# A change to a kernel

A Trainium2 kernel in Tile. Each change is traced through the code before it is run; then its result is given, and at the end why.

## The inputs

From the reference program:

~~~python
D_MODEL = 1024
BATCH = 1
SEQ = 256
DEPTH = 1
MIX_WIDTH = D_MODEL
S5_WIDTH = D_MODEL // 4
S5_GROUP_DIM = 16
S5_GROUPS = S5_WIDTH // S5_GROUP_DIM
S5_STATE = 64
SSD_INNER = MIX_WIDTH - S5_WIDTH
SSD_HEAD_DIM = 64
SSD_HEADS = SSD_INNER // SSD_HEAD_DIM
SSD_GROUPS = 4
SSD_HPG = SSD_HEADS // SSD_GROUPS
SSD_STATE = 128
SSD_CONV = 4
SSD_CHUNK = 128
SSD_CONV_DIM = SSD_INNER + 2 * SSD_GROUPS * SSD_STATE
IN_COLS = S5_WIDTH + SSD_INNER + SSD_CONV_DIM + SSD_HEADS
MEM_LEN = 256
XA_HEADS = 4
XA_HEAD_DIM = D_MODEL // XA_HEADS
D_FF = 256 * ((8 * D_MODEL // 3 + 255) // 256)
FFN_CONV = 3
NORM_EPS = 1e-6
DEPTH_2 = 2
N_MIXERS = 3
ROPE_THETA = 500000.0
BLOCK = 128
NEG_INF = -1e30
SWA_HEADS = 16
SWA_KV_HEADS = 4
SWA_HEAD_DIM = D_MODEL // SWA_HEADS
SWA_GROUP = SWA_HEADS // SWA_KV_HEADS
SWA_WINDOW = 128
SWA_ROT = SWA_HEAD_DIM // 4
RWKV_HEAD_DIM = 64
RWKV_HEADS = D_MODEL // RWKV_HEAD_DIM
RWKV_DECAY_LORA = 64
RWKV_A_LORA = 64
RWKV_GATE_LORA = 160
def setup_inputs(seed=0):
    out = dict(first_inputs(seed))
    for name, value in second_inputs(seed + 1).items():
        if name != "x":
            out[name + "_2"] = value
    return out
def setup_inputs(seed=0):
    import zlib
    import numpy as np
    out = dict(_drawn_inputs(seed))
    spreads = {}
    factors = {'s5_lambda_re': 200.0,
     's5_lambda_im': 3.067,
     's5_log_dt': 3.193,
     's5_b_re': 4.183,
     's5_b_im': 4.206,
     's5_c_re': 4.318,
     's5_c_im': 4.279,
     'ssd_conv_b': 3.603,
     'ssd_d': 4.634,
     'ssd_norm_w': 2.705,
     'xa_norm_w': 8.0,
     'mem_norm_w': 8.0,
     'ffn_norm_w': 3.228,
     'ffn_conv_b': 8.0,
     'swa_q_gain_2': 7.111,
     'swa_k_gain_2': 7.47,
     'swa_sinks_2': 8.0,
     'rwkv_w1_2': 4.171,
     'rwkv_w2_2': 4.148,
     'rwkv_lnx_b_2': 24.393,
     'ffn_conv_b_2': 3.328,
     'rwkv_lnx_w_2': 3.202}
    for name, (base, spread) in spreads.items():
        noise = np.random.default_rng([zlib.crc32(name.encode()), seed]).standard_normal(out[name].shape)
        drawn = base * np.exp(spread * noise) if base else spread * noise
        out[name] = __import__('jax').numpy.asarray(drawn.astype(out[name].dtype))
    for name, factor in factors.items():
        out[name] = (out[name] * factor).astype(out[name].dtype)
    return out
~~~

## The kernel

This version passes the check below. Parts that the changes do not touch are left out, as marked.

~~~python
import math
from itertools import chain
from contextlib import ExitStack
import numpy as np
import concourse.bass as bass
import concourse.tile as tile
from concourse import mybir
F32 = mybir.dt.float32
FR = mybir.dt.float32r
I32 = mybir.dt.int32
AF = mybir.ActivationFunctionType
ALU = mybir.AluOpType
AX = mybir.AxisListType
PSUM = bass.MemoryType.PSUM
T = 256
D = 1024
KD = 8
# ... lines 18 to 23 left out
        self.at = {}
# ... lines 25 to 33 left out
        self.at[name] = pieces
# ... lines 35 to 59 left out
WL = layout()
# ... lines 61 to 63 left out
        self.at = {}
    def add(self, name, *shape):
        size = int(np.prod(shape))
        self.at[name] = (self.n, shape)
# ... lines 68 to 194 left out
    def put(arr, name, a, rows=128):
        o, shape = LAYOUTS[arr].at[name]
        par[arr][:rows, o:o + int(np.prod(shape))] = np.asarray(a).reshape(rows, -1)
    def p(name, a, rows=128):
        put(next(n for n in ("par0", "par", "parm", "pars", "para") if name in LAYOUTS[n].at), name, a, rows)
    def p2(name, a, rows=128):
# ... lines 201 to 276 left out
        self.k, self.n, self.pool, self.tiles = k, n, pool or k.sp, []
# ... lines 278 to 288 left out
class K:
    def __init__(self, ctx, tc, I, O, dbg=None):
        self.tc, self.nc, self.I, self.O = tc, tc.nc, I, O
# ... lines 292 to 300 left out
        self.ident = self.p("ident")
        self.ones = self.p("ones")
    def open_psum(self, acc, ps):
        self.psum = ExitStack()
        enter = lambda n, b: self.psum.enter_context(self.tc.tile_pool(name=n, bufs=b, space=PSUM, reuse_waits="tile"))
        self.pa, self.pm = enter("pa", acc), enter("pm", ps)
# ... lines 307 to 312 left out
        self.rings, self.more, self.piece, self.raws = [(self.wp, 2)], None, 0, 2
# ... lines 314 to 322 left out
        self.rings, self.more, self.piece = [(self.wp, 2)], None, 0
    def more_weights(self, pieces):
        self.less_weights()
        self.more = self.tc.tile_pool(name="wm", bufs=1, side="right", reuse_waits="tile")
# ... lines 327 to 330 left out
        self.rings, self.more, self.piece = self.rings[:1], None, 0
# ... lines 332 to 341 left out
    def acc(self, shape=(128, 512), name="acc"):
        return self.pa.tile(list(shape), F32, tag="acc", name=name)
    def ps(self, shape=(128, 512), name="ps"):
        return self.pm.tile(list(shape), F32, tag="ps", name=name)
    def raw_tile(self):
        return self.wp.tile([128, 8, CW], F32, tag="raw", name="raw", bufs=self.raws)
    def raw(self, i, kt, k0=0):
        t = self.raw_tile()
        self.nc.sync.dma_start(t[:, :kt], self.I["wall"][i, :, k0 * CW:(k0 + kt) * CW].rearrange("p (k c) -> p k c", c=CW))
        return t
    def load(self, i, kt, low=None, k0=0, whole=False):
        nc = self.nc
        wp, pieces = self.rings[0 if self.piece < 2 else 1]
        self.piece = (self.piece + 1) % sum(n for _, n in self.rings)
        low = low or (nc.vector, nc.vector)
        raw = self.raw(i, kt, k0)
        out = []
        for k in range(0, kt, 4):
# ... lines 360 to 362 left out
            nc.scalar.copy(wh[:, :n], raw[:, k:k + n])
# ... lines 364 to 368 left out
    def weights(self, name, c, low=None, after=()):
        with ExitStack() as es:
            for i in after:
                es.enter_context(self.tc.issue_after(i.ins))
            return [w for i, _, kt in WL.at[name][c] for w in self.load(i, kt, low)]
    def mm3(self, ps, a, b, start, stop, shared=False):
        mm = self.nc.tensor.matmul
        mm(ps, a[0], b[0], start=start, stop=False, skip_group_check=shared)
        mm(ps, a[1], b[0], start=False, stop=False, skip_group_check=shared)
        mm(ps, a[0], b[1], start=False, stop=stop, skip_group_check=shared)
    def gemm_fm(self, name, xk, evac, pair=False, chunks=None, psum=None, ws=None):
        psum = psum or self.acc
        given = ws
        for c in chunks or range(len(WL.at[name])):
            ws = given or self.weights(name, c)
            both = psum() if pair else None
            for m in range(2):
                ps = both[:, m * T:(m + 1) * T] if pair else psum((128, T))
                for k, (wh, wl) in enumerate(ws):
                    cols = slice(m * 128, m * 128 + 128)
# ... lines 389 to 391 left out
            if pair:
                evac(c, both.rearrange("p (m t) -> p m t", t=T))
    def whole_fm(self, ws, x, evac):
        ps = self.acc((128, 2, T))
# ... lines 396 to 400 left out
    def whole_tm(self, ws, x, evac):
        ps = self.acc((128, 2, CW))
# ... lines 403 to 407 left out
    def piece_of(self, name, c):
        i, _, kt = WL.at[name][c][0]
        return self.raw(i, kt)
    def gemm_late(self, name, xk, evac, early, low=(None,) * 4, after=(), pair=False):
        ws, ps = {}, {}
        def part(c, ks, m):
            cols = slice(m * 128, m * 128 + 128)
            for k in ks:
                self.mm3(ps[c][:, m], tuple(w[:, cols] for w in ws[c][k]), xk(k), m == k == 0, k == KD - 1, True)
        for c in range(len(WL.at[name])):
            if c % 3 == 0:
                some = range(c, min(c + 3, len(WL.at[name])))
                for i in some:
                    ws[i] = self.weights(name, i, low[i], after if i == 3 else ())
                    ps[i] = self.acc((128, 2, T))
                for k in range(early):
                    for i in some:
                        for m in range(2):
                            part(i, (k,), m)
            for m in range(2):
                part(c, range(early, KD), m)
# ... lines 429 to 433 left out
    def gemm_tm(self, name, xk, evac, chunks=None, low=None, ahead=True):
        chunks = list(chunks or range(len(WL.at[name])))
# ... lines 436 to 438 left out
        for c, after in zip(chunks, chunks[1:] + [None]):
# ... lines 440 to 444 left out
            if len(w) <= KD:
                ps = self.acc((128, 2, CW))
            for h in range(2):
                p = ps[:, h] if len(w) <= KD else self.acc((128, CW))
# ... lines 449 to 456 left out
    def rsqrt(self, v, name, pool=None, y=None):
        nc = self.nc
        sp = pool or self.sp
        shape = list(v.shape)
# ... lines 461 to 465 left out
        for _ in range(3):
# ... lines 467 to 470 left out
    def split(self, x, h, l, g=None):
        nc = self.nc
        if g is None:
            nc.scalar.copy(h, x)
# ... lines 475 to 484 left out
        ps = self.ps((128, 2), "tsum") if out is None else out
# ... lines 486 to 490 left out
    def rstd(self, sums, n=D, eps=EPS, name="rs"):
# ... lines 492 to 494 left out
    def across(self, rs, name="rb", pool=None, copy=None):
        nc = self.nc
        dg = self.sp.tile([128, 2, 128], F32, tag="dg", name="dg", bufs=1)
        for h in range(2):
            nc.vector.tensor_scalar(dg[:, h], self.ident, rs[:, h:h + 1], None, op0=ALU.mult)
        ps = self.ps((128, T), "bc")
        nc.tensor.matmul(ps, self.ones, dg.rearrange("p a b -> p (a b)"), start=True, stop=True)
        rb = (pool or self.sp).tile([128, T], F32, tag=name, name=name, bufs=1)
        (copy or nc.scalar.copy)(rb, ps)
# ... lines 504 to 507 left out
        def put(m, ps=None):
# ... lines 509 to 527 left out
        V = self.nc.vector
        ps = self.ps((128, 4), "tsum")
# ... lines 530 to 536 left out
PLAN = {
# ... lines 538 to 549 left out
    'pfirst': 3,
    'mlow': 117,
    'xm': (0, 0, 0, 0, 0),
    'xe': 6,
    'qe': 4,
    'pq': 7,
    'tl': 1,
    'st': (1, 1, 1, 3, 1, 1, 1, 1),
    'rbp': 1,
    'se': 6,
    'psw': [3, 5],
    'f0': 1,
    'f1': 2,
    'ml': (8, 4, 8, 4, 4, 4),
    'fs': (3, 7),
    'kn': 6,
# ... lines 566 to 572 stand in the diff
    'e': {
        'bk00': 1, 'bk11': 0, 'ec0': 1, 'es01': 0, 'es10': 0, 'gl': 0, 'h00': 0, 'h04': 0, 'h05': 0, 'h06': 0,
        'h22': 0, 'ha0': 0, 'i100': 0, 'iz14': 1, 'iz15': 0, 'iz16': 0, 'ld11': 1, 'mv2': 1, 'na0': 1, 'pT010': 0,
        'pT110': 0, 'pT111': 1, 'pT301': 1, 'pu0000': 0, 'pu1000': 0, 'pu1110': 0, 'q82': 1, 'qT1': 1, 'qe11': 0,
        'qe41': 1, 'rl1': 0, 'rl2': 0, 'rl3': 1, 'ro1': 0, 'ro2': 0, 's20': 1, 's24': 0, 'sk10': 1, 'sk11': 1,
        'sm110': 1, 'sp0000': 0, 'sp1001': 1, 'sp1010': 2, 'sp1101': 1, 'su0010': 0, 'su0011': 0, 'sy001': 1,
        'vh00': 0, 'vl00': 0, 'wo2': 1, 'wo3': 2, 'xp10': 0, 'xt3': 0,
    },
}
class Tiles:
    def __init__(self, t):
        self.t = t
    def __getitem__(self, at):
        at = list(at)
        if isinstance(at[1], slice):
            n = (at[1].start + 4) % KD
            at[1] = slice(n, n + at[1].stop - at[1].start)
# ... lines 590 to 592 left out
def ch(name, default, *options):
    return options[PLAN["e"].get(name, default)]
class Mixer(K):
    def fetch(self, t, src):
        src = src.rearrange("(h p) d -> p h d", p=128)
        for i in range(4):
            w = slice(256 * i, 256 * i + 256)
            self.nc.sync.dma_start(t[:, :, w], src[:, :, w])
    def token_rstd(self, t):
        sums = self.sp.tile([128, 2, 2], F32, tag="xpart", name="xpart")
        for i in range(2):
            for h in range(2):
                self.nc.scalar.activation(self.acc((128, 512), "junk"), t[:, h, 512 * i:512 * i + 512], AF.Square,
# ... lines 606 to 609 left out
    def to_fm(self, t, m, psum):
        ps = psum((128, 2, T), "tp")
        for i in range(2):
            for h in range(2):
                c = (m + i) * 128
                self.nc.tensor.transpose(ps[:, i, h * 128:h * 128 + 128], t[:, h, c:c + 128], self.ident)
        return ps
    def start(self, pool):
# ... lines 618 to 626 left out
        idle = self.acc((128, 256), "idle")
        fill = lambda: nc.tensor.matmul(idle, z[:, :128], z, start=True, stop=True)
        for _ in range(PLAN["f0"]):
            fill()
        for m in range(0, KD, 2):
            ps = self.to_fm(t, m, self.ps)
            for _ in range(PLAN["f1"]):
# ... lines 634 to 640 left out
        for m, ps in enumerate(pss):
            ch(f"xT{m}", 0, nc.vector.tensor_copy, nc.scalar.copy)(xT[:, 2 * m:2 * m + 2], ps)
        return xT, xs, rs, rb, ws
    def s5_params(self, pl, tp):
        nc, V, G = self.nc, self.nc.vector, self.nc.gpsimd
        n = [0]
        def tl(shape=(128, 8), dt=F32, pl=tp):
            n[0] += 1
            return pl.tile(list(shape), dt, tag=f"s5p{n[0]}", name=f"s5p{n[0]}")
# ... lines 650 to 665 left out
        V.scalar_tensor_tensor(mag, tn, 1.0, den, op0=ALU.add, op1=ALU.mult)
        V.scalar_tensor_tensor(mag1, tn, 2.0, den, op0=ALU.mult, op1=ALU.mult)
# ... lines 668 to 704 left out
        fr = fre[:, :, None].to_broadcast([128, 8, 32])
        fi = fim[:, :, None].to_broadcast([128, 8, 32])
# ... lines 707 to 714 left out
        def late():
            ps = self.ps((128, 4, 128), "tp")
            for j, bb in enumerate((bbr, bbi)):
                for q in range(2):
                    nc.tensor.transpose(ps[:, 2 * j + q], bb[:, 4 * q:4 * q + 4].rearrange("p a b -> p (a b)"), self.ident)
            nc.scalar.copy(bt.rearrange("p j q n -> p (j q) n"), ps)
            G.tensor_scalar(nci, self.p("s5_ci"), -1.0, None, op0=ALU.mult)
        return mag, cs, sn, bt, nci, late
    def s5_tables(self, pl, up, cs, sn):
        V, G = self.nc.vector, self.nc.gpsimd
        C = pl.tile([128, 8, T], F32, tag="s5C", name="s5C")
        S = pl.tile([128, 8, T], F32, tag="s5S", name="s5S")
# ... lines 727 to 729 left out
        G.memset(S[:, :, 0:1], 0.0)
        c, s = cs, sn
        n = 1
        while n < T:
            cb = c[:, :, None].to_broadcast([128, 8, n])
            sb = s[:, :, None].to_broadcast([128, 8, n])
            t = u[:, :, :n]
            E = V if n in PLAN["tv"] else G
            t2 = w[:, :, :n] if n in PLAN["tv"] else t
            G.tensor_mul(C[:, :, n:2 * n], C[:, :, 0:n], cb)
            G.tensor_mul(t, S[:, :, 0:n], sb)
            G.tensor_sub(C[:, :, n:2 * n], C[:, :, n:2 * n], t)
            E.tensor_mul(S[:, :, n:2 * n], S[:, :, 0:n], cb)
            E.tensor_mul(t2, C[:, :, 0:n], sb)
            E.tensor_add(S[:, :, n:2 * n], S[:, :, n:2 * n], t2)
# ... lines 745 to 752 left out
        return C, S
    def s5(self, pl, out, uT, prm, tabs, ws):
        nc, V, G = self.nc, self.nc.vector, self.nc.gpsimd
        mag, _, _, bt, nci, _ = prm
        C, S = tabs
        cr = self.p("s5_cr")
        d = self.p("s5_d")
        def tl(name, bufs=2):
            return pl.tile([128, T], F32, bufs=bufs, tag=name, name=name)
        for q in range(2):
            py = self.py[:, q]
            for j in range(4):
                t = 4 * q + j
                rows = slice(32 * j, 32 * j + 32)
                pb = self.ps((128, 2, T), "s5pb")
                for i in range(2):
                    nc.tensor.matmul(pb[:, i], bt[rows, i, q], uT[rows, q], start=True, stop=True,
                                     tile_position=(32 * j, 0))
                w = [tl(f"s5w{i}") for i in range(4)]
                V.tensor_mul(w[0], pb[:, 0], C[:, t])
                V.tensor_mul(w[1], pb[:, 1], S[:, t])
                V.tensor_mul(w[2], pb[:, 1], C[:, t])
                V.tensor_mul(w[3], pb[:, 0], S[:, t])
                ch(f"s0{t}", 0, G, V).tensor_add(w[0], w[0], w[1])
                ch(f"s2{t}", 0, G, V).tensor_sub(w[2], w[2], w[3])
                g = w[1], w[3]
                mb = mag[:, t:t + 1].to_broadcast([128, T])
# ... lines 780 to 782 left out
                ch(f"h0{t}", 0, V, G).tensor_mul(h[0], g[0], C[:, t])
                V.tensor_mul(h[1], g[1], S[:, t])
                ch(f"h2{t}", 0, G, V).tensor_mul(h[2], g[1], C[:, t])
                (V if PLAN["hv"] >> t & 1 else G).tensor_mul(h[3], g[0], S[:, t])
                ch(f"hs{t}", 0, V, G).tensor_sub(h[0], h[0], h[1])
                ch(f"ha{t}", 0, G, V).tensor_add(h[2], h[2], h[3])
# ... lines 789 to 800 left out
        for m in range(2):
            ps = self.ps((128, T), "glu")
            cols = slice(m * 128, m * 128 + 128)
# ... lines 804 to 811 left out
    def ssd_dt(self, pl, xT, rs):
        nc, V, G = self.nc, self.nc.vector, self.nc.gpsimd
        H = 12
        def tl(name, shape=(128, 2, H)):
            return pl.tile(list(shape), F32, tag=name, name=name)
        w = tl("wdt", (128, 8, H))
        G.tensor_mul(w, self.p("w_dt"), self.p("g_mix")[:, :, None].to_broadcast([128, 8, H]))
        ps = self.ps((128, 2, H), "pdt")
# ... lines 820 to 827 left out
        V.tensor_scalar(z, e, 2.0, None, op0=ALU.add)
# ... lines 829 to 837 left out
        V.scalar_tensor_tensor(dt, x, 0.0, s, op0=ALU.max, op1=ALU.add)
# ... lines 839 to 841 left out
        V.scalar_tensor_tensor(da, dt, -1.0, a[:, None, :].to_broadcast([128, 2, H]), op0=ALU.mult, op1=ALU.mult)
        ps = self.ps((128, 3, H), "pacs")
# ... lines 844 to 851 left out
    def ssd(self, pl, xbc, sz, dts, sq, out):
        nc, V, G = self.nc, self.nc.vector, self.nc.gpsimd
        mm = nc.tensor.matmul
# ... lines 855 to 858 left out
        X, B, C = ([at(f"{n}{i}") for i in range(k)] for n, k in (("X", 6), ("B", 4), ("C", 4)))
# ... lines 860 to 863 left out
        V.tensor_scalar(half, gain, 0.5, None, op0=ALU.mult)
        cbs, sts, bts = {}, {}, {}
        def values(j):
            ps = self.ps((128, 2, 128), "tp")
            for c in range(2):
                nc.tensor.transpose(ps[:, c], X[j][:, c * 128:c * 128 + 128], self.ident)
            w = slice(j * 128, j * 128 + 128)
# ... lines 871 to 876 left out
            ps = self.ps((128, 128), "tp")
# ... lines 878 to 940 left out
    def mixer(self, kT, v):
        nc, V, G = self.nc, self.nc.vector, self.nc.gpsimd
        with ExitStack() as es:
# ... lines 944 to 984 left out
            with ExitStack() as on:
                tp = on.enter_context(self.tc.tile_pool(name="s5t", bufs=1, reuse_waits="tile"))
# ... lines 987 to 1071 left out
    def cross(self, xT, x, sq, kT, v):
        nc, V, G = self.nc, self.nc.vector, self.nc.gpsimd
        mem = self.mem
        rb = self.across(self.rstd(self.token_sums(sq)))
        for _ in range(PLAN["xm"][0]):
            next(mem, None)
        x2, sq2, keep = self.residual(xT, self.p("g_ffn"))
        with self.tc.tile_pool(name="xa", bufs=2, reuse_waits="tile") as pl:
            oh, ol = self.halves(tag="xo", pool=pl)
            def head(c, ps):
# ... lines 1082 to 1096 left out
                tp = self.ps((128, 2, T), "xat")
# ... lines 1098 to 1123 left out
    def ffn(self, n, x, rb, taps, put, early=None):
        nc, V = self.nc, self.nc.vector
        both = n > 0
        cw, cb = self.p(f"f{n}_w"), self.p(f"f{n}_b")
        with self.tc.tile_pool(name="ffn", bufs=2, reuse_waits="tile") as pl:
# ... lines 1129 to 1154 left out
        G = self.nc.gpsimd
        def one(name, shape, dt=F32):
# ... lines 1157 to 1161 left out
        G.tensor_copy(mb, self.p("mask"))
# ... lines 1163 to 1178 left out
    def swa(self, xT, x, scales, tables):
        nc, V, G = self.nc, self.nc.vector, self.nc.gpsimd
# ... lines 1181 to 1186 left out
        with self.tc.tile_pool(name="swa", bufs=2, reuse_waits="tile") as pl:
# ... lines 1188 to 1194 left out
            def head_norm(c, q):
# ... lines 1196 to 1207 left out
                E = ch(f"ro{c}", 0, V, G)
# ... lines 1209 to 1211 left out
            def put(c, h, ps):
# ... lines 1213 to 1227 left out
                if c < 4:
                    tp = self.ps((128, 2, T), "tp")
# ... lines 1230 to 1239 left out
                else:
# ... lines 1241 to 1244 left out
                    for n in range(0, 4, 2):
                        tp = self.ps((128, 2, T), "tp")
# ... lines 1247 to 1256 left out
            def unit(g, h):
                hq = slice(h * 128, h * 128 + 128)
                other = slice((1 - h) * 128, (1 - h) * 128 + 128)
# ... lines 1260 to 1262 left out
                for j in range(2):
                    ps = self.ps((128, 2, T), "sws")
                    s.append(ps)
                    nc.tensor.matmul(ps[:, :, other], idb, mb[:, h, None, :].to_broadcast([128, 2, 128]), start=True, stop=False,
                                     skip_group_check=True)
# ... lines 1268 to 1282 left out
                for m in range(2):
                    tp = self.ps((128, 4, 128), "swt")
                    for j in range(4):
                        nc.tensor.transpose(tp[:, j], p[:, j, m * 128:m * 128 + 128], self.ident)
                    ch(f"pT{g}{h}{m}", m, nc.scalar.copy, V.tensor_copy)(pT[:, m], tp)
# ... lines 1288 to 1294 left out
                V.tensor_mul(ot, o, sm[:, :, None].to_broadcast([128, 4, 64]))
                for j in range(2):
                    nc.tensor.transpose(po[:, 1, j], ot[:, 2 * j:2 * j + 2].rearrange("p a d -> p (a d)"), self.ident)
                self.split(po[:, 1], oh[:, 2 * g:2 * g + 2, hq], ol[:, 2 * g:2 * g + 2, hq])
            live = []
            def step(n=1):
                for _ in range(n):
# ... lines 1302 to 1304 left out
            self.gemm_tm("qkv", lambda k: (x[0][:, k], x[1][:, k]), put, chunks=[4, 5, 0, 1, 2, 3], low=ch("wq", 0, (V, G), (V, V), (G, G)))
# ... lines 1306 to 1310 left out
            self.gemm_late("so", lambda k: (oh[:, k], ol[:, k]), keep, PLAN["se"], [ch(f"wo{i}", 0, (V, V), (V, G), (G, G)) for i in range(4)])
# ... lines 1312 to 1315 left out
    def rwkv(self, xT, sq):
        nc, V, G = self.nc, self.nc.vector, self.nc.gpsimd
        mm = nc.tensor.matmul
# ... lines 1319 to 1321 left out
        def one(name, shape, dt=F32):
            return pl.tile(list(shape), dt, tag=name, name=name)
# ... lines 1324 to 1335 left out
        def piece(name, c):
            i, _, kt = WL.at[name][c][0]
            return self.raw(i, kt)
        def products(ps, w, x, m):
            for k in range(KD):
                mm(ps, w[:, k, m * 128:m * 128 + 128], x[:, k], start=k == 0, stop=k == KD - 1)
# ... lines 1342 to 1349 left out
        with self.tc.tile_pool(name="rm", bufs=1, reuse_waits="tile") as pm:
# ... lines 1351 to 1370 left out
            def first_mix(i):
# ... lines 1372 to 1382 left out
                while live or m < KD:
# ... lines 1384 to 1386 left out
                    for _ in range(2):
# ... lines 1388 to 1393 left out
            fill = lambda: mm(idle, self.ident, xT[:, 5], start=True, stop=True)
            for _ in range(PLAN["fs"][0]):
                fill()
            with self.tc.manual_schedule(engines={mybir.EngineType.DVE}):
                sums = self.token_sums(sq)
                with self.tc.issue_after(self.after_sums.ins):
                    for _ in range(PLAN["fs"][1]):
                        fill()
                rb = self.across(self.rstd(sums), copy=V.tensor_copy)
# ... lines 1403 to 1406 left out
            ws = [piece("rk", c) for c in range(2)]
            ps = [self.acc((128, 2, T)) for _ in range(2)]
            for k in range(KD):
                for c in range(2):
                    for m in range(2):
                        mm(ps[c][:, m], ws[c][:, k, m * 128:m * 128 + 128], xk[:, k], start=m == k == 0, stop=k == KD - 1, skip_group_check=True)
            sqs = []
            for c in range(2):
                nc.scalar.copy(kT[:, 2 * c:2 * c + 2], ps[c].rearrange("p (m t) -> p m t", t=T) if len(ps[c].shape) == 2 else ps[c])
                sqs += [square(j, pm) for j in (2 * c, 2 * c + 1)]
            for c in range(2):
                w, ps = piece("rr", c), self.acc((128, 2, T))
                for m in range(2):
                    products(ps[:, m], w, mixes[0], m)
                nc.scalar.copy(rT[:, 2 * c:2 * c + 2], ps)
# ... lines 1422 to 1424 left out
            for m, (t, i) in enumerate(((tw, 1), (ta, 4))):
                ps = self.acc((128, T))
# ... lines 1427 to 1429 left out
        def rest(pool):
            for name, i, dst in (("rk", 2, kT), ("rr", 0, rT)):
                sqs = []
                for c in (2, 3):
# ... lines 1434 to 1436 left out
                    nc.scalar.copy(dst[:, 2 * c:2 * c + 2], ps)
                    if name == "rk":
                        sqs += [square(j, pool) for j in (2 * c, 2 * c + 1)]
                    yield
                if name == "rk":
# ... lines 1442 to 1449 left out
            for c in range(4):
# ... lines 1451 to 1453 left out
                nc.scalar.copy(vT[:, 2 * c:2 * c + 2], ps)
# ... lines 1455 to 1457 left out
        def pool(b, name, on=None):
            return (on or ctx[b]).enter_context(self.tc.tile_pool(name=f"{name}{b}", bufs=1, side=side[b], reuse_waits="tile"))
        def interleave(first, second=iter(()), each=1, after=1):
            for n, _ in enumerate(first, 1):
                if n % after == 0:
                    for _ in range(each):
                        next(second, None)
            for _ in second:
                pass
        S0 = self.rwkv_tiles(pool(0, "rc"), 0)
        def repool(acc, ps):
            self.psum.close()
            self.open_psum(acc, ps)
# ... lines 1471 to 1473 left out
        with ExitStack() as on:
            interleave(rest(self.wp), self.rwkv_inverse(pool(0, "rs", on), S0, self.acc, 0), each=3)
# ... lines 1476 to 1479 left out
        on = ExitStack()
        scan1, n1, count = None, 0, PLAN["es"]
        next(scan0)
        def prepare():
            for _ in self.rwkv_products(pool(1, "re", on), S1, 1, R, krT, kT, rT, tw, ta):
                yield PLAN["e2"][0]
            on.close()
            for _ in self.rwkv_inverse(pool(1, "rs", on), S1, self.acc, 1):
# ... lines 1488 to 1495 left out
        for n, _ in enumerate(scan0):
# ... lines 1497 to 1508 left out
        for c in range(4):
# ... lines 1510 to 1512 left out
            nc.scalar.copy(ws[c][0], raw)
            ch(f"rl{c}", 0, V, G).tensor_sub(ws[c][1], raw, ws[c][0].bitcast(F32))
        interleave(scan1,
                   chain(self.rwkv_gate(pn, 0, kT, vT, gg, g2), self.rwkv_norm(pn, 0, rT, kT, vT, oh, ol, self.acc, self.acc),
# ... lines 1517 to 1519 left out
        norm = self.rwkv_norm(pn, 1, rT, kT, vT, oh, ol, self.ps, self.acc)
        for _ in range(PLAN["ng"]):
# ... lines 1522 to 1525 left out
        pss = [self.ps((128, 2, T), "ro") for _ in range(4)]
        def part(c, m, w, k0):
            for k in range(4):
                a, x = tuple(v[:, k, m * 128:m * 128 + 128] for v in w), (oh[:, k0 + k], ol[:, k0 + k])
                for i, (u, v) in enumerate(((0, 0), (1, 0), (0, 1))):
                    mm(pss[c][:, m], a[u], x[v], start=k0 + m + k + i == 0, stop=k0 > 0 and k == 3 and i == 2, skip_group_check=True)
        for c in range(4):
            for m in range(2):
                part(c, m, ws[c], 0)
        self.open_weights()
        x2, sq2, keep = self.residual(xT, P("g_ch")[:, 1])
        for c in range(4):
            w = self.load(WL.at["ro"][c][0][0], 4, k0=4, low=ch(f"ro{c}", 0, (G, G), (V, V)), whole=True)
            for m in range(2):
                part(c, m, w, 4)
# ... lines 1541 to 1545 left out
        ps = psum((128, 2, 8), "hsum")
# ... lines 1547 to 1550 left out
    def head_rows(self, pool, r, name, psum):
        n = r.shape[2]
        ps = psum((n, T), "hrow")
        for h in range(2):
            self.nc.tensor.transpose(ps[:, h * 128:h * 128 + 128], r[:, h], self.ident)
        t = pool.tile([n, T], F32, tag=name, name=name)
        self.nc.scalar.copy(t, ps)
        return t
    def rwkv_tiles(self, pool, b):
        def tl(name, shape):
            return pool.tile(list(shape), F32, tag=name, name=name)
        return {
            "SA": [[tl(f"SA{d}{j}", (128, 2, 4, 128)) for j in range(4)] for d in range(2)],
            "AB": tl("AB", (128, 2, 32, 64)),
# ... lines 1565 to 1567 left out
    def rwkv_products(self, pool, S, b, R, krT, kT, rT, tw, ta):
        nc, V, G = self.nc, self.nc.vector, self.nc.gpsimd
        mm = nc.tensor.matmul
        P = self.p
        C = 64
        E5 = math.exp(-0.5)
        m0 = 4 * b
        def tl(name, shape, bufs=1):
            return pool.tile(list(shape), F32, tag=name, name=name, bufs=bufs)
        w2 = tl("w2", (128, 2, 512))
        w = self.I["wall"][WL.at["wa2"][0][0][0]].rearrange("p (k c) -> p k c", c=D)
        nc.sync.dma_start(w2, w[:, :, 512 * b:512 * b + 512])
        kkr = self.head_rows(pool, R["kkr"][b], "kkrow", self.ps)
        nkk, c1, c0, hw, ha, half = (R[n] for n in ("nkk", "c1", "c0", "hw", "ha", "half"))
        rs = tl("rst", (128, 4, 64))
        G.memset(rs, 1.0)
        G.memset(rs[:, :, 0:1], 0.0)
        lo, hi = slice(0, 64), slice(64, 128)
# ... lines 1586 to 1611 stand in the diff
        for E in Es:
            G.memset(E[:, :, 0:1], 1.0)
        for j in range(4):
            m = m0 + j
            ps = self.acc((128, T), "hbc")
            mm(ps, P("hot", 8)[:, j], kkr, start=True, stop=True)
            kkn = krT[:, KD]
            V.scalar_tensor_tensor(kkn, kT[:, m], nkk[:, m:m + 1], ps, op0=ALU.mult, op1=ALU.mult)
            kds = []
            for d in range(2):
                ps = (self.ps if b else self.acc)((128, 2, T))
                kb, th = tl("kb", (128, 2, T), 3), []
                for i, (x, bias) in enumerate(((tw, hw), (ta, ha))):
                    mm(ps[:, i], w2[:, i, j * 128:j * 128 + 128], x[:, d], start=True, stop=True)
                    t = kb[:, 1] if i else tl("th0", (128, T), 2)
# ... lines 1627 to 1629 left out
                kind = ch(f"ld{b}{d}", 0, None, G, V)
                if kind:
                    kind.tensor_scalar(ld, ld, -0.5 * E5, -0.5 * E5, op0=ALU.mult, op1=ALU.add)
                else:
                    nc.scalar.activation(ld, ld, AF.Identity, scale=-0.5 * E5, bias=half)
                nc.scalar.activation(kb[:, 0], kb[:, 1], AF.Identity, scale=c1[:, m:m + 1], bias=c0[:, m:m + 1])
                nc.scalar.activation(kb[:, 1], kb[:, 1], AF.Identity, scale=-0.5, bias=R["nhalf"])
                V.tensor_tensor_scan(ld, rs.rearrange("p a b -> p (a b)"), ld, 0.0, op0=ALU.mult, op1=ALU.add)
                c = c4(ld)
                E = Es[d]
                nc.scalar.activation(E[:, :, at], c, AF.Exp)
                nc.scalar.activation(ld, ld, AF.Exp, scale=-1.0)
                En = c
                ch(f"ec{b}", 0, G.tensor_copy, nc.scalar.copy)(S["EC"][:, d, :, j], E[:, :, C])
                kr, kk = krT[:, KD:KD + m + 2:m + 1], krT[:, (m + 4) % KD:KD + 1:KD - (m + 4) % KD]
# ... lines 1645 to 1662 stand in the diff
                    back(*pending.pop())
                pending.append((d, j, BK))
                yield
            G.tensor_add(kds[0], kds[0], kds[1][:, ::-1])
            G.tensor_mul(kT[:, m], kds[0], rT[:, m])
        back(*pending.pop())
    def rwkv_inverse(self, pool, S, small, b):
        nc, V, G = self.nc, self.nc.vector, self.nc.gpsimd
        mm = nc.tensor.matmul
        N = S["AB"][:, 0]
        self.ib = b
        def tl(name):
            return pool.tile([128, 32, 32], F32, tag=name, name=name)
        X, Z, T1 = tl("X"), tl("Z"), tl("T1")
        lower = T1.rearrange("p a b -> p (a b)")
        nc.sync.dma_start(lower, self.I["lower"].to_broadcast([128, 1024]))
# ... lines 1679 to 1682 left out
        for s in range(1, 31):
            n = 31 - s
            z = Z[:, s + 1:, :s]
            ch(f"iz{self.ib}{s // 5}", 0, V, G).tensor_mul(z, X[:, s + 1:, s:s + 1].to_broadcast([128, n, s]), X[:, s:s + 1, :s].to_broadcast([128, n, s]))
# ... lines 1687 to 1692 left out
        both = [(slice(64 * h, 64 * h + 32), slice(64 * h + 32, 64 * h + 64)) for h in range(2)]
        copies = nc.scalar.copy, V.tensor_copy
        for _, r2 in both:
            G.tensor_copy(N[r2, :, 32:], N[r2, :, :32])
        for g0 in (0, 16):
            ps = small((128, 16, 32), "rW")
            for g in range(g0, g0 + 16):
                for r1, r2 in both:
                    mm(ps[r2, g - g0], N[r1, g, 32:], T1[r1, g], start=True, stop=True)
            for (_, r2), copy in zip(both, copies):
                copy(T1[r2, g0:g0 + 16], ps[r2])
        for g0 in (0, 16):
            ps = small((128, 16, 32), "rW")
            for g in range(g0, g0 + 16):
                for r1, r2 in both:
                    mm(ps[r1, g - g0], T1[r2, g], N[r2, g, 32:], start=True, stop=True)
            for (r1, _), copy in zip(both, copies):
                copy(N[r1, g0:g0 + 16, 32:], ps[r1])
        for _, r2 in both:
            G.memset(N[r2, :, :32], 0.0)
    def rwkv_scan(self, pool, S, b, vT, yT):
        nc, V, G = self.nc, self.nc.vector, self.nc.gpsimd
        mm = nc.tensor.matmul
        C = 64
        m0 = 4 * b
        lo, hi = slice(0, 64), slice(64, 128)
        both = ((0, lo), (1, hi))
        ring = [self.acc if b else self.ps]
        TT, AR, EC = S["AB"][:, 0], S["AB"][:, 1], S["EC"]
        ident = self.ident
        first = pool("rx")
        def tl(name, shape):
            return first.tile(list(shape), F32, tag=name, name=name)
# ... lines 1726 to 1728 left out
        for d in range(2):
            G.memset(W[d][0][lo, :, 0], 0.0)
            G.memset(W[d][0][hi, :, 1], 0.0)
            G.memset(PU[d][lo, :, 1], 0.0)
            G.memset(PU[d][hi, :, 0], 0.0)
        def values(d, i):
# ... lines 1735 to 1739 left out
            for j in range(4):
                mm(ps[hi, j, 0], x[:, j], ident[:, lo], start=True, stop=True)
                mm(ps[lo, j, 1], x[:, j], ident[:, hi], start=True, stop=True)
            w = W[d][i % 2]
            ch(f"vl{b}{d}", 0, nc.scalar.copy, V.tensor_copy)(w[hi, :, 0], ps[hi, :, 0])
            ch(f"vh{b}{d}", 0, nc.scalar.copy, V.tensor_copy)(w[lo, :, 1], ps[lo, :, 1])
# ... lines 1746 to 1749 left out
        def finish(i, yp):
            for d in range(2):
                for j in range(4):
                    mm(yp[d][:, j], PU[d][:, j].rearrange("p h c -> p (h c)"), AR[:, 16 * d + 4 * j + i], start=False, stop=True,
                       skip_group_check=True)
                t0 = C * i if d == 0 else C * (3 - i)
                y = yT[:, m0:m0 + 4, t0:t0 + C]
                if d == 1:
                    y = y[:, :, ::-1]
                if i < 2:
                    ch(f"sy{b}{d}{i}", 0, nc.scalar.copy, V.tensor_copy)(y, yp[d])
                else:
                    V.tensor_add(y, y, yp[d])
        for i in range(4):
            last = i == 3
            if b and i == 1:
                ring[0] = self.ps
            t1, yp, mp = [None, None], [None, None], [None, None]
            for d in range(2):
                w = W[d][i % 2]
                t1[d] = ring[0]((128, 2, 4, C), "rPU")
                for j in range(4):
                    for h, rows in both:
                        mm(t1[d][rows, 0, j], S["SA"][d][j][:, h, i, 0:C], w[:, j, h], start=True, stop=True)
                for h, rows in both:
                    ch(f"pu{b}{d}{h}{i // 2}", 0, nc.scalar.copy, V.tensor_copy)(PU[d][rows, :, h], t1[d][rows, 0])
            yield
            for d in range(2):
                w = W[d][i % 2]
                yp[d] = ring[0]((128, 4, C), "rY")
                for j in range(4):
                    for h, rows in both:
                        mm(yp[d][rows, j], w[:, j, h], S["SA"][d][j][:, h, i, C:], start=j == 0, stop=False, skip_group_check=True)
            yield
            for d in range(2):
                for j in range(4):
                    for h, rows in both:
                        mm(t1[d][rows, 1, j], TT[:, 16 * d + 4 * j + i], PU[d][:, j, h], start=True, stop=True)
            for d in range(2):
                w, up = W[d][i % 2], t1[d][:, 1]
                for h, rows in both:
                    ch(f"su{b}{d}{h}{i // 2}", 0, nc.scalar.copy, V.tensor_copy)(w[rows, :, h], up[rows])
            for d in range(2):
                w = W[d][i % 2]
                for h, rows in both:
                    ch(f"sp{b}{d}{h}{i // 2}", b, nc.scalar.copy, V.tensor_copy, G.tensor_copy)(PU[d][rows, :, h], w[rows, :, h])
                if not last:
                    mp[d] = ring[0]((128, 4, C), "rM")
                    if i > 0:
                        mm(mp[d], ident, MC[d], start=True, stop=False, skip_group_check=True)
            yield
            for d in range(2):
                w = W[d][i % 2]
                if not last:
                    ec = EC[:, d, i, :, None].to_broadcast([128, 4, C])
                    for j in range(4):
                        for h, rows in both:
                            mm(mp[d][rows, j], S["BT"][d][j][:, h, i], w[:, j, h], start=i == 0 and j == 0, stop=True, skip_group_check=True)
                    nxt = W[d][(i + 1) % 2]
                    for h, rows in both:
                        V.tensor_mul(nxt[rows, :, h], mp[d][rows], ec[rows])
            yield
            finish(i, yp)
# ... lines 1813 to 1815 left out
            if i < 2:
                for d in range(2):
                    for h, rows in both:
                        ch(f"sm{b}{d}{h}", b, nc.scalar.copy, V.tensor_copy, G.tensor_copy)(MC[d][rows], W[d][(i + 1) % 2][rows, :, h])
    def rwkv_gate(self, pl, b, rk, vT, gg, g2):
        nc, V, G = self.nc, self.nc.vector, self.nc.gpsimd
        mm = nc.tensor.matmul
        P = self.p
        for m in range(4 * b, 4 * b + 4):
            bl = pl.tile([128, 128], F32, tag="rkb", name="rkb", bufs=2)
            G.tensor_scalar(bl, P("block"), P("r_k")[:, m:m + 1], None, op0=ALU.mult)
            pb = self.acc((128, 2, T), "gate")
            mm(pb[:, 0], bl, rk[:, m], start=True, stop=True)
            for k in range(2):
                mm(pb[:, 1], g2[:, k, m * 128:m * 128 + 128], gg[:, k], start=k == 0, stop=k == 1)
            V.tensor_mul(rk[:, m], pb[:, 0], vT[:, m])
            V.scalar_tensor_tensor(rk[:, m], rk[:, m], P("ln_b")[:, m:m + 1], pb[:, 1], op0=ALU.add, op1=ALU.mult)
            kind = ch(f"gv{b}", 0, None, V)
            if kind:
                V.tensor_scalar(vT[:, m], pb[:, 1], P("ln_w")[:, m:m + 1], None, op0=ALU.mult)
            else:
                nc.scalar.activation(vT[:, m], pb[:, 1], AF.Copy, scale=P("ln_w")[:, m:m + 1])
            yield
    def rwkv_norm(self, pl, b, yT, rk, vT, oh, ol, psum, small):
        nc, V = self.nc, self.nc.vector
        mm = nc.tensor.matmul
        P = self.p
        def tl(name, shape, bufs=1):
            return pl.tile(list(shape), F32, tag=name, name=name, bufs=bufs)
        cent = tl("cent", (128, 128))
        V.scalar_tensor_tensor(cent, P("block"), -1.0 / 64, self.ident, op0=ALU.mult, op1=ALU.add)
        yc, sqs = [], []
        for j in range(4):
            m = 4 * b + j
            ps = psum((128, T), "gnc")
            mm(ps, cent, yT[:, m], start=True, stop=True)
            s = tl("gns", (128, T), 4)
            nc.scalar.activation(s, ps, AF.Square)
            ch(f"ny{b}", 0, V.tensor_copy, nc.scalar.copy)(yT[:, m], ps)
# ... lines 1855 to 1858 left out
        rows = self.head_rows(pl, self.rsqrt(v, "gnr", pl), "gnrow", small)
        yield
        for j in range(4):
            m = 4 * b + j
            ps = small((128, T), "hbc")
            mm(ps, P("hot", 8)[:, j], rows, start=True, stop=True)
            y = vT[:, m]
            ch(f"nm{b}", 0, self.nc.gpsimd, V).tensor_mul(y, y, yT[:, m])
            V.tensor_mul(y, y, ps)
            ch(f"na{b}", 0, V, self.nc.gpsimd).tensor_add(y, y, rk[:, m])
            self.split(y, oh[:, m], ol[:, m])
            yield
    def run(self):
        nc = self.nc
        pool = lambda n: self.tc.tile_pool(name=n, bufs=1, reuse_waits="tile")
        with pool("kv") as kv:
# ... lines 1875 to 1877 left out
            with pool("pmix") as self.parm:
                self.open_psum(3, 4)
                with self.tc.tile_pool(name="py", bufs=1, space=PSUM) as py:
# ... lines 1881 to 1908 left out
        if PLAN["tl"]:
            def early():
                for m in range(KD):
                    tp = self.ps((128, 2, 128), "tp")
                    for h in range(2):
                        nc.tensor.transpose(tp[:, h], xT[:, m, h * 128:h * 128 + 128], self.ident)
                    nc.scalar.copy(out[:, :, m * 128:m * 128 + 128], tp)
# ... lines 1916 to 1923 left out
        else:
            def last(m, ps):
                nc.vector.tensor_add(xT[:, m], xT[:, m], ps)
                tp = self.ps((128, 2, 128), "tp")
                for h in range(2):
                    nc.tensor.transpose(tp[:, h], xT[:, m, h * 128:h * 128 + 128], self.ident)
                nc.scalar.copy(out[:, :, m * 128:m * 128 + 128], tp)
# ... lines 1931 to 1936 left out
def body(tc, I, O, dbg=None):
# ... lines 1938 to 1944 left out
    I = {k[3:]: nc.dram_tensor(k, v.shape, mybir.dt.from_np(v.dtype), kind="ExternalInput").ap() for k, v in arrays.items()}
# ... lines 1946 to 1950 left out
~~~

## The check

Each version is built for the chip and then run in the instruction-level simulator with its race detector on. The run must end, and the outputs must be finite and agree with the reference within bounds. A version can fail by a data race, a semaphore race, a deadlock, NaN or inf, wrong values, a read of memory that it has not written, or a refusal by the build. The simulator fills memory that was never written with NaN and refuses most reads of bytes that still belong to an earlier tile. Tile gives a tile its slot at its first write; tiles of one tag take their slots in the order in which the code first writes them, while other ready work may be reordered; a deadlock over slots is found when the kernel is built. The race detector takes semaphore waits and drains, with what follows from them, as order. Queue order serves between TensorE's matmuls and transposes, except in the row-tile case below; on another engine it does not order a compute instruction's write after an earlier compute instruction's read, whatever the distance. It also counts as data races, when nothing orders them, two engines on one PSUM bank and 32-partition quadrant, reads included; two matmuls from different row tiles of one tiling mode into one bank and quadrant; and two Pool instructions in which different Q7 cores both read or both write the same 16 partitions, the cores being counted from each operand's start partition. A wait on an engine's compute instruction covers its earlier compute instructions. Most reads of SBUF or PSUM bytes last written under another tensor's name are refused, padding included.

## Change 1, to the kernel above

~~~diff
--- before.py
+++ after.py
@@ -566,7 +566,6 @@
     'p1': (6, 2),
     'eg': (2, 3),
     'ng': 5,
-    'kz': (1, 1),
     'es': 4,
     'e2': (1.0, 0.35),
     'g1': 1,
@@ -1586,26 +1585,31 @@
         c4 = lambda a: a.rearrange("p (c t) -> p c t", t=C)
         at = slice(1, C + 1)
         mask = P("tri")
-        kz = PLAN["kz"][b]
         def back(d, j, BK):
             SA = S["SA"][d][j]
             g0 = 16 * d + 4 * j
-            for h, rows, other in ((0, lo, hi), (1, hi, lo)):
-                w = slice(C, 3 * C) if h == 0 else slice(0, 2 * C)
-                ps = self.acc((128, 4, 2 * C), "rA")
-                for q in range(4):
-                    rk = slice(0, 128) if kz else rows
-                    mm(ps[:, q], BK[rk, q, w], SA[rk, h, q], start=True, stop=True)
-                V.tensor_mul(SA[other, h], ps[other], mask[other, None, :].to_broadcast([64, 4, 2 * C]))
-                ab = S["AB"][rows, 1, g0:g0 + 4]
-                V.tensor_mul(ab, ps[rows, :, C:], mask[rows, None, C:].to_broadcast([64, 4, C]))
-                q1, q2 = slice(64 * h, 64 * h + 32), slice(64 * h + 32, 64 * h + 64)
-                copy = ch(f"nv{b}{h}", int((b, h) == (0, 1)), nc.scalar.copy, V.tensor_copy)
-                copy(S["AB"][q1, 0, g0:g0 + 4], ps[q1, :, :C])
-                copy(S["AB"][q2, 0, g0:g0 + 4, :32], ps[q2, :, 32:C])
+            pk, pb = (self.acc((128, 4, 2 * C), "rA") for _ in range(2))
+            for q in range(4):
+                for rows, other in ((lo, hi), (hi, lo)):
+                    mm(pk[other, q], BK[rows, q, :C], SA[rows, 0, q], start=True, stop=True)
+                    mm(pb[rows, q], BK[rows, q, C:], SA[rows, 0, q], start=True, stop=True)
+            Q = tl("SQ", (128, 4, 2 * C), 2 - b)
+            V.tensor_mul(Q, pk, mask[:, None, :].to_broadcast([128, 4, 2 * C]))
+            V.tensor_mul(S["AB"][:, 1, g0:g0 + 4], pb[:, :, C:], mask[:, None, C:].to_broadcast([128, 4, C]))
+            nc.scalar.copy(S["AB"][:, 0, g0:g0 + 4], pb[:, :, :C])
+            nc.sync.dma_start(SA[hi, 1], SA[hi, 0])
+            nc.sync.dma_start(SA[lo, 1], Q[lo])
+            nc.sync.dma_start(SA[hi, 0], Q[hi])
+            for h, rows in ((0, lo), (1, hi)):
+                q2 = slice(64 * h + 32, 64 * h + 64)
+                nc.scalar.copy(S["AB"][q2, 0, g0:g0 + 4, :32], pb[q2, :, 32:C])
                 tp = self.acc((128, 3, C), "rT")
                 for q in range(3):
-                    nc.tensor.transpose(tp[:, q], BK[rows, q, w], self.ident[rows, rows])
+                    if h:
+                        nc.tensor.transpose(tp[:, q], BK[rows, q], self.ident[rows, rows])
+                    else:
+                        for x, k0 in ((hi, 0), (lo, C)):
+                            mm(tp[x, q], BK[rows, q, k0:k0 + C], self.ident[rows, rows], start=True, stop=True)
                 ch(f"bt{b}{h}", 0, nc.scalar.copy, V.tensor_copy)(S["BT"][d][j][:, h], tp)
         pending = []
         Es = [tl(f"E{i}", (128, 4, C + 1)) for i in range(2)]
@@ -1645,18 +1649,12 @@
                 if d:
                     kr, kk = kr[:, :, ::-1], kk[:, :, ::-1]
                 SA = S["SA"][d][j]
-                if kz:
-                    ch(f"z0{b}", 0, G, V).memset(SA[hi, 0], 0.0)
-                    ch(f"z1{b}", 0, G, V).memset(SA[lo, 1], 0.0)
-                for h, rows in ((0, lo), (1, hi)):
-                    e = E[rows]
-                    e = bass.AP(tensor=e.tensor, offset=e.offset, ap=[list(e.ap[0]), [1, 2], [C + 1, 4], [1, C]])
-                    V.tensor_mul(SA[rows, h].rearrange("p c (s t) -> p s c t", t=C), kr[rows].rearrange("p s (c t) -> p s c t", t=C), e)
+                e = bass.AP(tensor=E.tensor, offset=E.offset, ap=[list(E.ap[0]), [1, 2], [C + 1, 4], [1, C]])
+                V.tensor_mul(SA[:, 0].rearrange("p c (s t) -> p s c t", t=C), kr.rearrange("p s (c t) -> p s c t", t=C), e)
                 V.tensor_mul(kb, kb, kk)
-                BK = tl("BK", (128, 4, 3 * C), 2)
-                V.tensor_mul(BK[:, :, C:2 * C], c4(kb[:, 1]), En)
-                both = lambda a: a[:, :, None, :].to_broadcast([128, 4, 2, C])
-                V.tensor_mul(BK.rearrange("p c (s t) -> p c s t", t=C)[:, :, ::2], both(c4(kb[:, 0])), both(En))
+                BK = tl("BK", (128, 4, 2 * C), 2)
+                V.tensor_mul(BK.rearrange("p c (s t) -> p s c t", t=C), kb.rearrange("p s (c t) -> p s c t", t=C),
+                             En[:, None].to_broadcast([128, 2, 4, C]))
                 kd = kb[:, 0]
                 kds.append(kd)
                 if pending:
~~~

### Trace

1. The diff, hunk by hunk.
- Hunk 1: drops `PLAN['kz']`.
- Hunk 2, `back`: `kz` goes. Two PSUM tiles `pk`, `pb` (tag "acc", (128, 4, 128) fp32) replace one `ps` per head. The matmuls contract 64 partitions (`lo` or `hi`) into 64 output partitions. A new SBUF tile `Q` has tag "SQ" and bufs `2 - b`. The `AB` writes cover 128 partitions. Three SBUF-to-SBUF DMAs rearrange `SA`. `tp` is filled by transposes for h=1 and by identity matmuls for h=0.
- Hunk 3: the `SA` memsets go; `SA[:, 0]` is written for both heads in one multiply; `BK` shrinks to (128, 4, 128).

2. `kz`: the printed uses are all removed in hunks 2 and 3. Whether `both` in line 1658 survives is consistent with the diff, which removes the lambda together with its only use. No dangling name appears in the printed lines.

3. Old data layout. Old `BK` columns were [K, B, K], K from `kb[:, 0]`, B from `kb[:, 1]`. For h=0, `w = C:3C` gives [B, K]: `ps[lo]` holds the B product, `ps[hi]` the K product. For h=1, `w = 0:2C` gives [K, B]: `ps[lo]` holds K, `ps[hi]` holds B. So B lands on `rows`, K on `other`. New `BK` is [K, B] through "p c (s t) -> p s c t". `pk[other, q]` takes `BK[rows, q, :C]` (K) and `pb[rows, q]` takes `BK[rows, q, C:]` (B), against `SA[rows, 0, q]`, which now holds head `rows`' data. The products match the old ones.

4. SA rearrangement. `SA[hi, 1] <- SA[hi, 0]` moves head 1's own data; `SA[lo, 1] <- Q[lo]`, where `pk[lo]` is K of head 1, matches old `SA[other=lo, 1]`; `SA[hi, 0] <- Q[hi]` matches old `SA[hi, 0]`. Is `SA[hi, 0]` overwritten before the first DMA and the matmuls have read it? These are a read and a later write of one tracked tile, and Tile sets completion waits for them. All four quarters of `SA` are written before `rwkv_scan` reads them: `SA[:, 0]` by the multiply, `SA[:, 1]` by two DMAs. Removing the memsets leaves nothing unwritten.

5. AB. `AB[:, 1]` takes `pb[:, :, C:]` times the mask on all partitions, as the two old halves did. `AB[:, 0]` takes `pb[:, :, :C]` on all 128 partitions, then `q2` columns `:32` are overwritten from `pb[q2, :, 32:C]`. Both are `nc.scalar.copy` on one tile, write after write, tracked by Tile. The columns `AB[q2, 0, :, 32:]` gain extra data, which `rwkv_inverse` overwrites with `G.tensor_copy(N[r2, :, 32:], N[r2, :, :32])`. Lines 1679 to 1682 are left out. The values agree on what is printed.

6. BT. Old h=0 transposed [B, K]: B on output partitions lo, K on hi. New h=0: `(hi, 0)` writes `BK[lo, q, 0:C].T` (K) to `tp[hi, q]`, `(lo, C)` writes B to `tp[lo, q]`; shapes [64, 64] by [64, 64]. New h=1 transposes `BK[hi, q]` = [K, B], as before. In the h=0 tile both matmuls come from row tile 0, differing only in column tile, and the h=1 tile is a separate allocation. No two row tiles meet in one `tp`.

7. PSUM geometry of `pk` and `pb`. Each is 4 × 128 × 4 = 2048 bytes per partition, one bank each. The Trainium skill, TensorE: Matmul & The Clock Gate, states that the row tile follows the start partition of the operands and the column tile the start partition of the output. One trip of q issues:
- (lo, hi): `pk[hi, q]` from row tile 0, quadrants 2–3 of bank K; `pb[lo, q]` from row tile 0, quadrants 0–1 of bank B.
- (hi, lo): `pk[lo, q]` from row tile 64, quadrants 0–1 of bank K; `pb[hi, q]` from row tile 64, quadrants 2–3 of bank B.
Trips q=1, 2, 3 repeat this at columns 128q.

8. Do two row tiles write one bank and quadrant inside one `back`? Bank K quadrants 2–3 see only row tile 0, quadrants 0–1 only row tile 64. Bank B quadrants 0–1 see only row tile 0, quadrants 2–3 only row tile 64. Both row tiles share each bank, but never a quadrant. The check's rule names bank and quadrant together, and the Trainium skill, PSUM — Partial Sum Buffer, measured the collision for row tiles on one bank × quadrant, though the vendor text it quotes speaks of the bank alone. By the check's wording this is not a race. Each matmul has `start=True, stop=True`, so nothing accumulates and cleared bits do no harm.

9. Across slot reuse. A bank that held `pk` may next hold `pb` or `tp`, so quadrant 2 may pass from row tile 0 to row tile 64. Each tile is read over all 128 partitions by VectorE or ScalarE (`V.tensor_mul(Q, pk, ...)`, `pb` reads, the `BT` copy); those reads wait on the matmuls, and the next tile's first write waits for the slot's release, which depends on the reads. That chain of semaphore waits orders the old matmuls before the new.

10. Two engines on `pb`: `V.tensor_mul` and `nc.scalar.copy` both read bank B. Tile serializes same-bank pairs of two engines within one tile, so a wait sits between them. Each VectorE instruction has one PSUM input and one SBUF input; GpSimd touches no PSUM; the DMAs touch only SBUF.

11. Slots of "acc". `pk` and `pb` are live together: `pk[hi, 0]` is written first, `pb[lo, 0]` next, and `pk` is released only after `pk[lo, 3]`, so two slots are needed at once. Each `tp` follows; the first `tp` can use `pk`'s slot once `Q` is written. The "hbc" tile is released by the `kkn` multiply, and the `w2` product tile (in "acc" for b=0) is read in lines 1627 to 1629, which are left out. The acc count during this phase is also left out; the printed counts are 3 (`open_psum(3, 4)`, `'psw': [3, 5]`), with `'p1': (6, 2)` and `'eg': (2, 3)` of unstated use. For b=1 the generator interleaves with `scan0`, whose ring is `self.ps`. Two slots suffice in `back` on the printed lines.

12. Tag "SQ". With b=1, one slot: the next `Q` waits for the two DMAs from the previous `Q`, which wait on that earlier multiply and on earlier `SA` readers. No cycle forms. SBUF per partition: `BK` falls from 2 × 3072 to 2 × 2048 bytes (−2048), `SQ` adds 4096 for b=0 and 2048 for b=1. Net +2048 and 0; the total cannot be formed.

13. The hand-built `e` now spans 128 partitions with the same later dims; its largest offset is 1 + 3 × 65 + 63 = 259, inside the 260-element row. `En[:, None]` broadcasts (128, 4, 64) to (128, 2, 4, 64), three free dims, matching `kb` and `BK`.

14. Weighing. Values trace equal to the old ones and every read has a writer. The riskiest new access is the pair of row tiles writing into one bank, `pk[other, q]` and `pb[rows, q]`; the `(lo, hi), (hi, lo)` pairing keeps each row tile on its own quadrants, which closes it under the check's rule. The residual risks are a race if the rule were applied per bank, and SBUF space for b=0. The forecast is a pass.

Verdict before the run: it passes the check (chance of passing: 66 in 100).

### Result

The version passed the check.

## Why change 1 passed

A near version failed with a data race:

~~~text
PsumBankConflict: PSUM bank conflict (core 0): PE WRITE(rPU_9826) and the earlier PE WRITE(rPU_9826) both use PSUM bank 6, partitions 0-31, and nothing orders them: the earlier instruction is PE instruction #5634 and engine PE is only synchronized with PE instructions through #5625. PSUM collision: two Tensor Engine matmuls from different row tiles (stationary operands at SBUF partitions 64 and 0, tiling mode 64x64) write the same PSUM bank quadrant (partitions 0-63 and 0-63) without ordering. The PE array runs different row tiles of one tiling mode concurrently; on trn2 this is NRT error 1004 (PSUM_COLLISION) at 4 or more fp32 columns per matmul and silently wrong sums at 1-2 columns.
[cut]
~~~

From that version to this one (the hunks that bear on the fault; 2 others are left out):

~~~diff
--- before.py
+++ after.py
@@ -1591,17 +1591,24 @@
             pk, pb = (self.acc((128, 4, 2 * C), "rA") for _ in range(2))
             for q in range(4):
-                for rows, other, k0 in ((lo, hi, 2 * C), (hi, lo, 0)):
-                    mm(pk[other, q], BK[rows, q, k0:k0 + C], SA[rows, 0, q], start=True, stop=True)
-                    mm(pb[rows, q], BK[rows, q, C:2 * C], SA[rows, 0, q], start=True, stop=True)
-            V.tensor_mul(SA[:, 1], pk, mask[:, None, :].to_broadcast([128, 4, 2 * C]))
+                for rows, other in ((lo, hi), (hi, lo)):
+                    mm(pk[other, q], BK[rows, q, :C], SA[rows, 0, q], start=True, stop=True)
+                    mm(pb[rows, q], BK[rows, q, C:], SA[rows, 0, q], start=True, stop=True)
+            Q = tl("SQ", (128, 4, 2 * C), 2 - b)
+            V.tensor_mul(Q, pk, mask[:, None, :].to_broadcast([128, 4, 2 * C]))
             V.tensor_mul(S["AB"][:, 1, g0:g0 + 4], pb[:, :, C:], mask[:, None, C:].to_broadcast([128, 4, C]))
             nc.scalar.copy(S["AB"][:, 0, g0:g0 + 4], pb[:, :, :C])
+            nc.sync.dma_start(SA[hi, 1], SA[hi, 0])
+            nc.sync.dma_start(SA[lo, 1], Q[lo])
+            nc.sync.dma_start(SA[hi, 0], Q[hi])
             for h, rows in ((0, lo), (1, hi)):
-                w = slice(C, 3 * C) if h == 0 else slice(0, 2 * C)
                 q2 = slice(64 * h + 32, 64 * h + 64)
                 nc.scalar.copy(S["AB"][q2, 0, g0:g0 + 4, :32], pb[q2, :, 32:C])
                 tp = self.acc((128, 3, C), "rT")
                 for q in range(3):
-                    nc.tensor.transpose(tp[:, q], BK[rows, q, w], self.ident[rows, rows])
+                    if h:
+                        nc.tensor.transpose(tp[:, q], BK[rows, q], self.ident[rows, rows])
+                    else:
+                        for x, k0 in ((hi, 0), (lo, C)):
+                            mm(tp[x, q], BK[rows, q, k0:k0 + C], self.ident[rows, rows], start=True, stop=True)
                 ch(f"bt{b}{h}", 0, nc.scalar.copy, V.tensor_copy)(S["BT"][d][j][:, h], tp)
         pending = []
@@ -1761,10 +1767,7 @@
                 w = W[d][i % 2]
                 t1[d] = ring[0]((128, 2, 4, C), "rPU")
-                for part in (1, 0):
-                    for j in range(4):
-                        for h, rows in both:
-                            x = both[h ^ part][1]
-                            mm(t1[d][rows, 0, j], S["SA"][d][j][x, part, i, 0:C], w[x, j, h], start=part == 1 and j == 0, stop=part == 0,
-                               skip_group_check=True)
+                for j in range(4):
+                    for h, rows in both:
+                        mm(t1[d][rows, 0, j], S["SA"][d][j][:, h, i, 0:C], w[:, j, h], start=True, stop=True)
                 for h, rows in both:
                     ch(f"pu{b}{d}{h}{i // 2}", 0, nc.scalar.copy, V.tensor_copy)(PU[d][rows, :, h], t1[d][rows, 0])
~~~

The easiest break is two row tiles writing one PSUM bank and quadrant with nothing between them. The check's text states that rule, and the Trainium skill, PSUM — Partial Sum Buffer, measured the collision.

In `back`, the pairing `for rows, other in ((lo, hi), (hi, lo))` gives each quadrant of `pk` and `pb` one row tile.

The near version left `SA` in its new layout and split the scan's matmuls instead. In `mm(t1[d][rows, 0, j], S["SA"][d][j][x, part, i, 0:C], ...)` with `x = both[h ^ part][1]` and h=0, part 1 has its stationary operand at partition 64 and part 0 at partition 0. Both write `t1[d][lo]`. That matches the message: `rPU`, operands at 64 and 0, partitions 0-63. The passing kernel's `rPU` matmul reads `SA[:, h]` over all 128 partitions, so it has one row tile. This version keeps that form because `dma_start(SA[hi, 1], SA[hi, 0])` and the two DMAs from `Q` restore the old layout.

Message and skill partly disagree: the message speaks of a bank quadrant, while the vendor text quoted in the skill forbids different row tiles on the same bank at all. `pk` and `pb` each take both row tiles in one bank; the simulator pass settles nothing about that on the chip (not run).

The trace in hindsight. The forecast was right. Step 8 holds for `back`: each quadrant of `pk` and `pb` sees one row tile. The near version pairs them the same way, though, so that step does not separate the two runs. What separates them is the restored `SA` layout, which step 4 traced without noting that it spares the scan a split across row tiles, the near version's fault; the trace never checked the row tiles of the scan's matmuls. Step 5 rested on left-out lines of `rwkv_inverse`, step 11 on unprinted slot counts, and step 12 could not form its space total. The result settles these for the check: values agree, two "acc" slots were available, `SQ` fits, and the detector did not apply the rule per bank. The chip's behaviour with both row tiles in one bank stays open.

To carry over. When a change cuts matmuls to 64 contraction partitions or alters the layout of a tile that later matmuls read, list for every PSUM bank and quadrant the start partitions of the operands that write it, in the consumers as well as in the changed lines.
